# A change to a kernel

A Trainium2 kernel in raw Bass. Each change is traced through the code before it is run; then its result is given, and at the end why.

## The inputs

From the reference program:

~~~python
D_MODEL = 1024
BATCH = 1
SEQ = 2048
DEPTH = 1
DEC_BATCH = 1
DEC_SEQ = 32
PAST_LEN = 128
CHUNK = 64
QBLK = 128
MIX_WIDTH = D_MODEL
MLA_HEADS = 8
MLA_NOPE = 64
MLA_ROPE = 32
MLA_V = 64
Q_LORA = 384
KV_LORA = 256
ROPE_BASE = 10000.0
MLA_OUT = MLA_HEADS * MLA_V
MLA_IN = Q_LORA + KV_LORA + MLA_ROPE
MLA_SCALE = (MLA_NOPE + MLA_ROPE) ** -0.5
RWKV_HEADS = 8
RWKV_N = 64
RWKV_DIM = RWKV_HEADS * RWKV_N
DECAY_LORA = 64
AAA_LORA = 64
GATE_LORA = 128
RWKV_IN = 3 * RWKV_DIM + DECAY_LORA + AAA_LORA + GATE_LORA
IN_WIDTH = MLA_IN + RWKV_IN
N_GROUPS = 4
EXPERTS_PER_GROUP = 8
N_EXPERTS = N_GROUPS * EXPERTS_PER_GROUP
TOP_K = 2
D_EXPERT = 256
MOE_BLK = 256
LN_EPS = 1e-5
RMS_EPS = 1e-6
GN_EPS = 64e-5
NEG_INF = -1e30
DN_ALPHA = (2 * DEPTH) ** 0.25
DN_BETA = (8 * DEPTH) ** -0.25
kernel_name = "hybrid_mla_rwkv7_hmoe_stream_step"
F32 = jnp.float32
~~~

The reference program's inputs, by name, type and shape:

~~~text
x_prompt: float32 [1, 2048, 1024]
x_sample: float32 [1, 32, 1024]
cache_ckv: float32 [1, 1, 128, 256]
cache_kpe: float32 [1, 1, 128, 32]
state_wkv: float32 [1, 1, 8, 64, 64]
state_shift: float32 [1, 1, 1792]
w_in: float32 [1, 1024, 2464]
q_norm_g: float32 [1, 384]
kv_norm_g: float32 [1, 256]
w_uq: float32 [1, 384, 8, 96]
w_ukv: float32 [1, 256, 8, 128]
mu_shift: float32 [1, 1792]
w0: float32 [1, 512]
w2: float32 [1, 64, 512]
a0: float32 [1, 512]
a2: float32 [1, 64, 512]
g2: float32 [1, 128, 512]
k_k: float32 [1, 512]
k_a: float32 [1, 512]
r_k: float32 [1, 8, 64]
lnx_g: float32 [1, 512]
lnx_b: float32 [1, 512]
w_o: float32 [1, 1024, 1024]
ln1_g: float32 [1, 1024]
ln1_b: float32 [1, 1024]
w_gr: float32 [1, 1024, 4]
b_gr: float32 [1, 4]
w_er: float32 [1, 1024, 32]
b_er: float32 [1, 32]
w_eg: float32 [1, 32, 1024, 256]
w_eu: float32 [1, 32, 1024, 256]
w_ed: float32 [1, 32, 256, 1024]
ln2_g: float32 [1, 1024]
ln2_b: float32 [1, 1024]
~~~

## The kernel

This version passes the check below. Parts that the changes do not touch are left out, as marked.

~~~python
from contextlib import ExitStack
import numpy as np
import concourse.bass as bass
from concourse import mybir
F32 = mybir.dt.float32
I32 = mybir.dt.int32
ALU = mybir.AluOpType
ACT = mybir.ActivationFunctionType
AX = mybir.AxisListType
P = 128
D = 1024
SEQ, DEC, PAST = 2048, 32, 128
NT = SEQ // P + 1
TOK = NT * P
H = 8
# ... lines 16 to 23 left out
NG, EPG, FE = 4, 8, 256
NE = NG * EPG
NR = NG + NE
ASSIGN = 2 * (SEQ + DEC)
NBLK = (ASSIGN + NE * (P - 1)) // P
SLOTS = 4
# ... lines 30 to 118 left out
class Steps:
    def __init__(self, nc, ctx, name, names=None):
        self.sem = ctx.enter_context(nc.semaphore(name))
# ... lines 122 to 127 left out
    def whole(self):
        assert self.seen == self.per, (self.name, self.seen, self.per)
        self.seen = 0
    def done(self, turn, name):
        return self.per * (turn + 1) + self.names.index(name) + 1
class Dmas:
    def __init__(self, nc, ctx, name, n, start=0):
        self.sem = ctx.enter_context(nc.semaphore(name))
# ... lines 136 to 155 left out
    def do(self, ins, name):
        self.own.mark(ins, name)
        self.eng.wait_ge(self.own.sem, self.own.done(self.i, name))
# ... lines 159 to 177 left out
def woven(eng, count, a_steps, b_steps, front, back, order):
# ... lines 179 to 193 left out
    with eng.Fori(0, count - 1) as i:
        gens, turns = {}, []
# ... lines 196 to 205 left out
def layered(eng, count, stages, order):
    for _, _, steps, _ in stages:
# ... lines 208 to 210 left out
    def once(i):
        gens, turns = {}, []
# ... lines 213 to 232 left out
def bc(ap, n):
    return ap.unsqueeze(2).to_broadcast([ap.shape[0], ap.shape[1], n])
def bm(ap, n):
    return ap.unsqueeze(1).to_broadcast([ap.shape[0], n, ap.shape[1]])
def mixer(nc, io, scr):
    with ExitStack() as ctx:
        def sb(name, shape, dt=F32):
            return ctx.enter_context(nc.sbuf_tensor("mx_" + name, shape, dt))
# ... lines 241 to 248 left out
        ident = sb("ident", [P, P])
        cst = sb("cst", [P, 7, 64])
# ... lines 251 to 262 left out
        keep, shift0 = first[:, 0:1], first[:, 1:]
# ... lines 264 to 298 left out
        L, T = (sb(name, [P, 8, 64]) for name in "LT")
# ... lines 300 to 311 left out
        ones = sb("ones", [P, P])
# ... lines 313 to 316 left out
        ten, vec, act, pol = B["tensor"], B["vector"], B["scalar"], B["gpsimd"]
        oten, ovec, oact = (Steps(nc, ctx, "heads_" + n) for n in ("tensor", "vector", "scalar"))
        consts = Dmas(nc, ctx, "mx_consts", 13)
        w_part = [ctx.enter_context(nc.semaphore(f"mx_w_part{k}")) for k in range(5)]
        setup = ctx.enter_context(nc.semaphore("mx_setup"))
        passed = ctx.enter_context(nc.semaphore("mx_passed"))
        first_x, first_xT = (ctx.enter_context(nc.semaphore("mx_first_" + n)) for n in ("x", "xT"))
        biases = ctx.enter_context(nc.semaphore("mx_biases"))
        selected = ctx.enter_context(nc.semaphore("mx_selected"))
# ... lines 326 to 332 left out
        block = ctx.enter_context(nc.Block())
# ... lines 334 to 418 left out
        def _(g):
            for buf, val in ((cum, 0.0), (pr, 0.0), (S, 0.0), (ones, 1.0)):
                g.memset(buf[:], val).then_inc(setup, 1)
            g.wait_ge(setup, 4)
            g.wait_ge(consts.sem, consts.done(0))
            g.tensor_tensor(sel[:, 0:32], ident[:, 0:32], ident[:, 32:64], ALU.add).then_inc(selected, 1)
            for k in (2, 3):
                g.wait_ge(selected, k - 1)
                g.tensor_tensor(sel[:, 0:32], sel[:, 0:32], ident[:, 32 * k:32 * k + 32], ALU.add).then_inc(selected, 1)
            g.wait_ge(selected, 3)
            g.tensor_copy(sel[:, 32:48], sel[:, 16:32]).then_inc(selected, 1)
            g.tensor_copy(sel[:, 48:64], sel[:, 0:16]).then_inc(selected, 1)
            def rwkv(t):
                t.w(act, "exp_pos")
                t.w(vec, "u_r")
                t.w0(ten, "y1")
                t.do(g.tensor_tensor(AR[:, :, :, 1, :], halves(u[:, 0:4, :]), ep[:, :, :, 1:65], ALU.mult), "r_hat")
                t.w(vec, "kk_normed")
                t.do(g.tensor_tensor(t1[:], u[:, 0:4, :], kh[:], ALU.mult), "rk")
                t.do(g.tensor_tensor(t1[:], t1[:], bc(rkc, P), ALU.mult), "rkr")
                t.w(vec, "BB1")
                t.do(g.tensor_tensor(U, U, bm(one64[:], 8), ALU.add), "U_start")
                yield
            layered(g, NT, (("b", 1, pol, rwkv),), "")
        @block.scalar
        def _(a):
            a.wait_ge(consts.sem, consts.done(0))
# ... lines 446 to 574 left out
        def _(pe):
            pe.wait_ge(consts.sem, consts.done(0))
# ... lines 577 to 657 left out
            blocks = [(4 * c + q, q, slice(64 * c, 64 * c + 64), hs) for c in range(2) for q, _, hs in heads]
# ... lines 659 to 818 left out
        def _(v):
            v.wait_ge(consts.sem, consts.done(0))
# ... lines 821 to 858 left out
            def rwkv(t):
# ... lines 860 to 921 left out
                def pair(b):
# ... lines 923 to 983 left out
def attention(nc, io, scr):
# ... lines 985 to 990 left out
    def groups(j):
# ... lines 992 to 996 left out
    place = {c: n for n, c in enumerate(chunks)}
# ... lines 998 to 1001 left out
    def ends(n):
        return n == count - 1 or chunks[n + 1][:2] != chunks[n][:2]
    pairs = [(j, g, s) for j in range(NT) for g in range(len(groups(j))) for s in range(groups(j)[g][1])]
# ... lines 1005 to 1049 left out
    with ExitStack() as ctx:
        def sb(name, shape, dt=F32):
            return ctx.enter_context(nc.sbuf_tensor("at_" + name, shape, dt))
        bank = [ctx.enter_context(nc.psum_tensor(f"at_bank{b}", [P, 512], F32)) for b in range(8)]
        ident = sb("ident", [P, P])
# ... lines 1055 to 1065 left out
        ones = sb("ones", [P, 64])
# ... lines 1067 to 1072 left out
        ten, vec, act, pol = (Steps(nc, ctx, "attention_" + n, names) for n, names in (
            ("tensor", ten_names), ("vector", vec_names), ("scalar", act_names), ("gpsimd", pol_names)))
        latents = Dmas(nc, ctx, "at_latents", 10)
        setup = ctx.enter_context(nc.semaphore("at_setup"))
# ... lines 1077 to 1079 left out
        block = ctx.enter_context(nc.Block())
        turns = H // 2
# ... lines 1082 to 1084 left out
        @block.sync
        def _(sp):
            n = SEQ
            lt = scr["ckvT"].rearrange("(c p) n -> p c n", p=P)
# ... lines 1089 to 1091 left out
            for h, r in ((0, slice(NOPE, QK)), (1, slice(32, 64))):
                sp.dma_start(kT[h][r, 0:n], scr["kpeT"][:, 0:n]).then_inc(latents.sem, 16)
                sp.dma_start(kT[h][r, n:n + P], io["past_kpeT"]).then_inc(latents.sem, 16)
                sp.dma_start(kT[h][r, n + P:n + 2 * P], scr["kpeT"][:, n:n + P]).then_inc(latents.sem, 16)
            sp.dma_start(ident[:], io["ident"]).then_inc(latents.sem, 16)
            sp.sem_inc(o_out.sem, 16)
            last_scores = f"S{count - 1}"
            def loads(t, woven_in):
                t.ahead((ten, "V4", -1), (ten, last_scores, -1))
                i = t.i if isinstance(t.i, int) else sp.snap(t.i)
                heads = [bass.ds(2 * t.i + h if isinstance(t.i, int) else sp.snap(t.i * 2 + h), 1) for h in range(2)]
                yield
                t.w0(ten, "V4")
                for h, one in enumerate(heads):
# ... lines 1106 to 1109 left out
                q0, q1 = (scr["qT"][x].rearrange("a d n -> d (a n)") for x in heads)
# ... lines 1111 to 1113 left out
            def stores(t, woven_in):
                t.ahead((vec, last_out, 0))
                rows = bass.ds(t.i * P if isinstance(t.i, int) else sp.snap(t.i * P), P)
                yield
                t.w(vec, last_out)
                o_out.go(sp.dma_start(attnT[rows, :], o_sb[:].rearrange("p a n -> p (a n)")))
            woven(sp, turns, None, None, loads, stores, "abab")
            sp.wait_ge(o_out.sem, o_out.done(turns - 1))
        @block.gpsimd
        def _(g):
            g.memset(sums[:], 0.0).then_inc(setup, 1)
            g.memset(mx[:], -3e38).then_inc(setup, 1)
            g.memset(zero[:], 0.0).then_inc(setup, 1)
            g.memset(ones[:], 1.0).then_inc(setup, 1)
            g.memset(kT[1][0:32, :], 0.0).then_inc(setup, 1)
            g.memset(qT[1][0:32, :], 0.0).then_inc(setup, 1)
            g.wait_ge(setup, 6)
            def turn(t):
                for n in range(count):
                    wd, corner = width(n)
                    if corner:
                        if n >= NP:
                            t.w(ten, f"PT{n - NP}")
                        else:
                            t.w0(ten, f"PT{last_use[n]}")
                        t.mark(g.tensor_tensor(PQ[0:64, n % NP, wd - 64:wd], zero[0:64, :], zero[0:64, :], ALU.add), f"corner{n}")
            engine_loop(g, pol, turns, turn)
        @block.scalar
        def _(a):
# ... lines 1143 to 1174 left out
            engine_loop(a, act, turns, turn)
        @block.tensor
        def _(pe):
            pe.wait_ge(latents.sem, latents.done(0))
            pe.wait_ge(setup, 6)
            def scores(t, n):
                j, h, gi = chunks[n]
                k0 = groups(j)[gi][0]
# ... lines 1183 to 1187 left out
            def transposes(t, n):
# ... lines 1189 to 1194 left out
                for c in range(0, wd, P):
                    rows = min(P, wd - c)
                    ins = pe.transpose(bank[SB + n % TB][0:rows, c:c + P], PQ[:, n % NP, c:c + rows], ident[:, :])
                t.mark(ins, f"PT{n}")
            def values(t):
                for j in range(NT):
                    gs = groups(j)
                    for gi, (k0, k, last) in enumerate(gs):
                        m0, m1 = place[j, 0, gi], place[j, 1, gi]
# ... lines 1204 to 1209 left out
                        for s in range(k):
                            rows = last if s == k - 1 else P
                            end = gi == len(gs) - 1 and s == k - 1
                            for h, m in ((0, m0), (1, m1)):
                                ins = pe.matmul(bank[7][64 * h:64 * h + 64, 0:P], vals[0:rows, k0 + s, 64 * h:64 * h + 64],
                                                PT[0:rows, m % NPT, s, :], start=(gi == 0 and s == 0), stop=end)
# ... lines 1216 to 1218 left out
            def row_rec(t, j):
                t.w(vec, f"rec_wide{j}_1")
                t.mark(pe.transpose(bank[7][:, P:2 * P], wide[:].rearrange("p a n -> p (a n)"), ident[:, :]), f"recT{j}")
# ... lines 1222 to 1257 left out
            engine_loop(pe, ten, turns, turn)
        @block.vector
        def _(v):
            v.wait_ge(setup, 6)
            def maxima(t, n):
# ... lines 1263 to 1266 left out
                if corner:
                    v.tensor_reduce(mx[64:P, 0:1], b[64:P, wd - 64:wd], AX.X, ALU.max)
                    wd -= 64
                elif j == NT - 1:
                    v.tensor_reduce(mx[64:P, 0:1], b[64:P, 0:64], AX.X, ALU.max)
                t.do(v.tensor_reduce(mx[:, 1 + gi:2 + gi], b[:, 0:wd], AX.X, ALU.max), f"max{n}")
                if ends(n):
                    one = nm[:, j, h:h + 1]
                    t.do(v.tensor_reduce(one, mx[:, 0:2 + gi], AX.X, ALU.max, negate=True), f"rowmax{j}_{h}")
                    t.mark(v.tensor_scalar(nms[:, j, h:h + 1], one, SCALE, None, ALU.mult), f"negmax{j}_{h}")
            def row_sum(t, n):
                j, h, gi = chunks[n]
                t.w(act, f"exp{n}")
                t.do(v.tensor_reduce(total[:], sums[:, j, h, 0:2 + gi], AX.X, ALU.add), f"sum{j}_{h}")
# ... lines 1281 to 1286 left out
                t.mark(v.tensor_scalar(wide[:, h, :], ones[:], rec[:, 0:1], None, ALU.mult), f"rec_wide{j}_{h}")
# ... lines 1288 to 1292 left out
            def turn(t):
# ... lines 1294 to 1300 left out
                for n in range(steps + 1):
                    if n + AHEAD < count:
                        maxima(t, n + AHEAD)
                    if sum_names(n):
                        row_sum(t, n - LAG + 1)
                    if n - 1 in row_end:
                        output(t, row_end[n - 1])
                    if n < count:
                        t.w(ten, f"PT{n}")
                        if n >= NPT:
                            j, _, g = chunks[n - NPT]
                            t.w(ten, f"PV{j}_{g}")
                        wd, _ = width(n)
                        full, rest = wd // P, wd % P
                        b = bank[SB + n % TB]
                        ins = v.tensor_copy(PT[:, n % NPT, 0:full, :], b[:, 0:full * P].rearrange("p (a n) -> p a n", a=full))
                        if rest:
                            ins = v.tensor_copy(PT[0:rest, n % NPT, full, :], b[0:rest, full * P:(full + 1) * P])
# ... lines 1319 to 1325 stand in the diff
    with ExitStack() as ctx:
        def sb(name, shape, dt=F32):
            return ctx.enter_context(nc.sbuf_tensor("ro_" + name, shape, dt))
        bank = [ctx.enter_context(nc.psum_tensor(f"ro_bank{b}", [P, 512], F32)) for b in range(8)]
        b4 = [b[:, :].rearrange("p (a n) -> p a n", a=4) for b in bank]
        w_o = sb("w_o", [P, KC, D])
        w_r = sb("w_r", [P, KC, NR])
        rows = sb("rows", [P, 2, D])
        small = sb("small", [P, NR + NG + EPG])
        bias, prio4, prio8 = small[:, 0:NR], small[:, NR:NR + NG], small[:, NR + NG:]
        ident = sb("ident", [P, P])
        eps = sb("eps", [P, 1])
        vcol = sb("vcol", [P, NT])
        mix_a = sb("mix_a", [P, 4, P])
        mix_r = sb("mix_r", [P, 4, P])
        x = sb("x", [P, D])
        r = sb("r", [P, D])
        n = sb("n", [P, D])
        h = sb("h", [P, D])
        ha = sb("ha", [P, D])
        blank = sb("blank", [P, D])
# ... lines 1347 to 1353 left out
        ing = sb("ing", [P, NT, NE])
# ... lines 1355 to 1359 left out
        chosen = ctx.enter_context(nc.semaphore("ro_chosen"))
        exps = ctx.enter_context(nc.semaphore("ro_exps"))
        consts = Dmas(nc, ctx, "ro_consts", 7)
# ... lines 1363 to 1368 left out
        blanked = ctx.enter_context(nc.semaphore("ro_blanked"))
        block = ctx.enter_context(nc.Block())
        @block.sync
        def _(sp):
            for dst, src, k in ((w_o, io["w_o"], KC), (w_r, io["w_r"], KC)):
                sp.dma_start(dst[:], src.rearrange("p (a n) -> p a n", a=k)).then_inc(consts.sem, 16)
            sp.dma_start(rows[:], io["ln1"].rearrange("(o a) n -> o a n", o=1).to_broadcast([P, 2, D])).then_inc(consts.sem, 16)
            sp.dma_start(small[:], io["small"].to_broadcast([P, NR + NG + EPG])).then_inc(consts.sem, 16)
            sp.dma_start(ident[:], io["ident"]).then_inc(consts.sem, 16)
            sp.dma_start(eps[:], io["eps"]).then_inc(consts.sem, 16)
            sp.dma_start(vcol[:], io["vcol"]).then_inc(consts.sem, 16)
# ... lines 1380 to 1382 left out
            for name in ("hx", "acc"):
                blank_out.go(sp.dma_start(scr[name][TOK:TOK + P, :], blank[:]))
            def tile(t):
                static = isinstance(t.i, int)
                return (bass.ds(t.i * P if static else sp.snap(t.i * P), P), bass.ds(t.i if static else sp.snap(t.i), 1))
            def proj(t, woven_in):
# ... lines 1389 to 1392 left out
                mix_in.go(sp.dma_start(mix_r[:], scr["rwT"].rearrange("(c p) n -> p c n", p=P)[:, :, col]))
# ... lines 1394 to 1397 left out
            def route(t, woven_in):
# ... lines 1399 to 1402 left out
                h_out.go(sp.dma_start(scr["hx"][col, :], h[:]))
                t.w(bact, "scaled")
                acc_out.go(sp.dma_start(scr["acc"][col, :], ha[:]))
# ... lines 1406 to 1409 left out
        @block.gpsimd
        def _(g):
            g.memset(blank[:], 0.0).then_inc(blanked, 1)
            g.wait_ge(consts.sem, consts.done(0))
            def proj(t, woven_in):
                t.w(avec, "gain")
                t.w0(bten, "h_T1")
                t.w0(bact, "scaled")
                t.left(h_out)
                t.mark(g.tensor_tensor(h[:], n[:], rows[:, 1, :], ALU.add), "h")
                yield
            woven(g, NT, apol, None, proj, None, "")
        @block.scalar
        def _(a):
            a.wait_ge(consts.sem, consts.done(0))
            def proj(t, woven_in):
                yield
                t.w(avec, "stats")
                t.mark(a.activation(rstd[:], mv[:, 1:2], ACT.Sqrt, bias=eps[:, 0:1]), "root")
                t.w(avec, "shift")
                t.w0(apol, "h")
                t.mark(a.activation(n[:], r[:], ACT.Identity, bias=nmr[:, 0:1], scale=rstd[:, 0:1]), "normed")
            def route(t, woven_in):
                t.w(apol, "h")
                t.left(acc_out)
                t.mark(a.activation(ha[:], h[:], ACT.Copy, scale=ALPHA), "scaled")
                for k in range(2):
                    t.w(bten, f"h_T{k}")
                    t.mark(a.activation(hT[:, 4 * k:4 * k + 4, :], b4[3 + k], ACT.Copy), f"h_T{k}")
                yield
            woven(a, NT, aact, bact, proj, route, "aba")
            a.wait_ge(chosen, 2)
            a.activation(eg[:], eg[:], ACT.Exp).then_inc(exps, 1)
            a.wait_ge(chosen, ROUTE_GAP)
            a.activation(one[:, 4, :], one[:, 3, :], ACT.Exp).then_inc(exps, 1)
        @block.tensor
        def _(pe):
            pe.wait_ge(consts.sem, consts.done(0))
            def half(b, mix, k0, start):
                for k in range(4):
                    ins = pe.matmul(bank[1 + b][:, :], mix[:, k, :], w_o[:, k0 + k, b * 512:(b + 1) * 512],
                                    start=(start and k == 0), stop=(not start and k == 3))
                return ins
            def proj(t, woven_in):
                t.arrived(mix_in)
                t.w0(avec, "residual")
                half(0, mix_r, 4, True)
                t.mark(half(1, mix_r, 4, True), "first_half")
                t.arrived(at_in)
                half(0, mix_a, 0, False)
                yield
                t.mark(half(1, mix_a, 0, False), "out_proj")
                yield
            def route(t, woven_in):
                t.w(apol, "h")
                for k in range(2):
                    for c in range(4):
                        ins = pe.transpose(b4[3 + k][:, c, :], h[:, (4 * k + c) * P:(4 * k + c + 1) * P], ident[:, :])
                    t.mark(ins, f"h_T{k}")
                yield
                t.w(bact, "h_T1")
                t.w0(bvec, "logits")
                for k in range(KC):
                    ins = pe.matmul(bank[5][:, 0:NR], hT[:, k, :], w_r[:, k, :], start=(k == 0), stop=(k == KC - 1))
                t.mark(ins, "logits")
            woven(pe, NT, aten, bten, proj, route, "abab")
        @block.vector
        def _(v):
            v.wait_ge(consts.sem, consts.done(0))
            def proj(t, woven_in):
# ... lines 1480 to 1497 left out
                do(v.tensor_tensor(n[:], n[:], rows[:, 0, :], ALU.mult), "gain")
                yield
            def route(t, woven_in):
                t.w(bten, "logits")
                t.mark(v.tensor_tensor(lgs[:, bass.ds(t.i * NR, NR)], bank[5][:, 0:NR], bias, ALU.add), "logits")
# ... lines 1503 to 1506 left out
            def do(ins):
                count[0] += 1
                ins.then_inc(chosen, 1)
                v.wait_ge(chosen, count[0])
# ... lines 1511 to 1513 left out
            groups, experts_ = lg[:, :, 0:NG], lg[:, :, NG:NR]
            top, first, prob, gap, egap, share = (one[:, k, :] for k in range(6))
            do(v.tensor_reduce(top, groups, AX.X, ALU.max))
            tt(eg[:], groups, bc(top, NG), ALU.subtract)
            tt(ohg[:], groups, bc(top, NG), ALU.is_equal)
            tt(ohg[:], ohg[:], bm(prio4, NT), ALU.mult)
            do(v.tensor_reduce(first, ohg[:], AX.X, ALU.max))
            tt(ohg[:], ohg[:], bc(first, NG), ALU.is_equal)
            v.wait_ge(exps, 1)
            do(v.tensor_reduce(prob, eg[:], AX.X, ALU.add))
# ... lines 1524 to 1526 left out
            do(v.tensor_reduce(ein[:], ing[:].rearrange("p t (g e) -> p t e g", g=NG), AX.X, ALU.add))
            for k, (src, dst) in enumerate(((ein, o1), (e2, o2))):
                m = one[:, 6 + k, :]
                do(v.tensor_reduce(m, src[:], AX.X, ALU.max))
                tt(pr8[:], src[:], bc(m, EPG), ALU.is_equal)
                tt(pr8[:], pr8[:], bm(prio8, NT), ALU.mult)
                do(v.tensor_reduce(first, pr8[:], AX.X, ALU.max))
                tt(dst[:], pr8[:], bc(first, EPG), ALU.is_equal)
                if k == 0:
                    do(v.scalar_tensor_tensor(out=e2[:], in0=o1[:], scalar=-1e30, in1=ein[:], op0=ALU.mult, op1=ALU.add))
            tt(gap, one[:, 7, :], one[:, 6, :], ALU.subtract)
            assert count[0] == ROUTE_GAP, count[0]
            v.wait_ge(exps, 2)
            do(v.tensor_scalar(share, egap, 1.0, None, ALU.add))
            do(v.reciprocal(share, share))
            tt(share, share, prob, ALU.mult)
            do(v.tensor_copy(gate[:, 0:NT], share))
            tt(gate[:, NT:2 * NT], egap, share, ALU.mult)
            tt(ohg[:], ohg[:], bc(vcol[:, :], NG), ALU.mult)
            for k, o in enumerate((o1, o2)):
                out = oh[:, k * NT * NE:(k + 1) * NT * NE]
                tt(out.rearrange("p (t g e) -> p t g e", g=NG, e=EPG),
                   ohg[:].unsqueeze(3).to_broadcast([P, NT, NG, EPG]),
# ... lines 1550 to 1564 stand in the diff
        ident = cst[:, 0, :]
# ... lines 1566 to 1625 stand in the diff
            def do(ins):
# ... lines 1627 to 1643 stand in the diff
                do(v.tensor_tensor(base[:, t + 1, :], base[:, t, :], c, ALU.add))
            b = pb[0][:, 0:SPLIT].rearrange("p (t e) -> p t e", e=NE)
            do(v.tensor_tensor(ranks[:, 0:NT - 1, :], base[:, 0:NT - 1, :], b, ALU.add))
            do(v.tensor_tensor(ranks[:, NT - 1, :], base[:, NT - 1, :], pb[1][:, 0:NE], ALU.add))
# ... lines 1648 to 1654 stand in the diff
            for s in range(2):
                o = oh[:, s * NT * NE:(s + 1) * NT * NE].rearrange("p (t e) -> p t e", e=NE)
                do(v.tensor_tensor(tmp[:], o, ranks[:], ALU.mult))
# ... lines 1658 to 1681 stand in the diff
            return ctx.enter_context(nc.sbuf_tensor("ex_" + name, shape, dt))
        FC = FE // P
        bank = [ctx.enter_context(nc.psum_tensor(f"ex_bank{b}", [P, 512], F32)) for b in range(8)]
        b4 = [b[:, :].rearrange("p (a n) -> p a n", a=4) for b in bank]
        ident = sb("ident", [P, P])
        nought = sb("nought", [P, 1])
        spare = [sb(f"spare{s}", [P, 1]) for s in range(2)]
        spare_y = [sb(f"spare_y{s}", [P, 1]) for s in range(2)]
        dest = [sb(f"dest{s}", [P, 1], I32) for s in range(2)]
        gcol = [sb(f"gcol{s}", [P, 1]) for s in range(2)]
        started = ctx.enter_context(nc.semaphore("ex_started"))
        wg, wu, wd = sb("wg", [P, SLOTS, KC * FE]), sb("wu", [P, SLOTS, KC * FE]), sb("wd", [P, SLOTS, FC * D])
        idx, x, xT, th, hid, hT, y = ([sb(f"{n}{s}", shape, dt) for s in range(2)] for n, shape, dt in (
            ("idx", [P, 1], I32), ("x", [P, D], F32), ("xT", [P, KC, P], F32), ("th", [P, FE], F32),
            ("hid", [P, FE], F32), ("hT", [P, FC, P], F32), ("y", [P, D], F32)))
        A = {n: Steps(nc, ctx, "up_" + n) for n in ("tensor", "vector", "scalar", "gpsimd")}
        B = {n: Steps(nc, ctx, "down_" + n) for n in ("tensor", "scalar", "gpsimd")}
        aten, avec, aact, apol = A["tensor"], A["vector"], A["scalar"], A["gpsimd"]
        bten, bact, bpol = B["tensor"], B["scalar"], B["gpsimd"]
        const = Dmas(nc, ctx, "ex_const", 1)
        w_in = [Dmas(nc, ctx, f"ex_w_in{s}", 3, 1) for s in range(SLOTS)]
        ready = ctx.enter_context(nc.semaphore("ex_weights_ready"))
        x_in = [Dmas(nc, ctx, f"ex_x_in{s}", 1) for s in range(2)]
        y_add = [Dmas(nc, ctx, f"ex_y_add{s}", 1) for s in range(2)]
        block = ctx.enter_context(nc.Block())
        turns = NBLK // 2
        @block.sync
        def _(sp):
            sp.dma_start(ident[:], io["ident"]).then_inc(const.sem, 16)
            for s in range(SLOTS):
                sp.sem_inc(w_in[s].sem, 16 * 3)
            def turn(t):
                ends = [sp.value_load(keep["free_at"][0:1, bass.ds(t.i * SLOTS + s, 1)], min_val=0,
                                      max_val=NBLK) for s in range(SLOTS)]
                free_at = [sp.snap(e * (bten.per // 2) + bten.per) for e in ends]
                es = [bass.ds(sp.snap(t.i * SLOTS + s), 1) for s in range(SLOTS)]
                t.ahead(*[(w_in[(s - 2) % SLOTS], None, -1 if s < 2 else 0) for s in range(SLOTS)])
                for s, e in enumerate(es):
                    t._wait(w_in[(s - 2) % SLOTS], None, -1 if s < 2 else 0)
                    sp.sem_inc(ready, 1)
                    sp.wait_ge(bten.sem, free_at[s])
                    for dst, src, k in ((wg, io["w_eg"], KC), (wu, io["w_eu"], KC), (wd, io["w_ed"], FC)):
                        w_in[s].go(sp.dma_start(dst[:, s, :], src[e].rearrange("a (p k) n -> (a p) (k n)", k=k)))
            engine_loop(sp, None, NE // SLOTS, turn)
            for s in range(SLOTS - 2, SLOTS):
                sp.wait_ge(w_in[s].sem, w_in[s].done(NE // SLOTS - 1))
                sp.sem_inc(ready, 1)
        @block.gpsimd
        def _(g):
# ... lines 1731 to 1734 left out
            def gathers(t):
                for s in range(2):
                    t.w0(aten, f"x_T{s}1")
                    t.do(g.tensor_copy(idx[s][:], keep["tokens"][:, bass.ds(t.i * 2 + s, 1)]), f"idx{s}")
                    g.tensor_tensor(spare[s][:], nought[:], nought[:], ALU.add)
                    x_in[s].go(g.indirect_dma_start(x[s][:], None, scr["hx"],
                                                    bass.IndirectOffsetOnAxis(ap=idx[s][:, 0:1], axis=0)))
            def gates(t):
                for s in range(2):
                    t.w0(bact, f"y{s}")
                    t.mark(g.tensor_copy(gcol[s][:], keep["onehot"][:, bass.ds(t.i * 2 + s, 1)]), f"gate{s}")
            def add(t, s):
# ... lines 1747 to 1750 left out
                t.do(g.tensor_copy(dest[s][:], keep["tokens"][:, bass.ds(t.i * 2 + s, 1)]), f"dest{s}")
                t.w(bact, f"y{s}")
                g.tensor_tensor(spare_y[s][:], nought[:], nought[:], ALU.add)
                y_add[s].go(g.indirect_dma_start(scr["acc"], bass.IndirectOffsetOnAxis(ap=dest[s][:, 0:1], axis=0),
                                                 y[s][:], None, compute_op=ALU.add))
            def turn(i, more):
# ... lines 1757 to 1759 left out
                if more:
                    up = Turn(g, apol, i + 2)
                    gathers(up)
                    apol.whole()
                add(down, 1)
                bpol.whole()
            for i in range(2):
                gathers(Turn(g, apol, i))
                apol.whole()
            turn(0, True)
            with g.Fori(1, turns - 2) as i:
                turn(i, True)
            for i in range(turns - 2, turns):
                turn(i, False)
            for s in range(2):
                g.wait_ge(y_add[s].sem, y_add[s].done(turns - 1))
        @block.scalar
        def _(a):
            def up(t, woven_in):
                for s in range(2):
                    for k in range(2):
                        t.w(aten, f"x_T{s}{k}")
                        t.mark(a.activation(xT[s][:, 4 * k:4 * k + 4, :], b4[2 * s + k], ACT.Copy), f"x_T{s}{k}")
                yield
                for s in range(2):
                    t.w(aten, f"gate{s}")
                    t.w0(avec, f"hidden{s}")
                    t.mark(a.activation(th[s][:], bank[4][:, 0:FE], ACT.Tanh, scale=0.5), f"tanh{s}")
                    yield
            def down(t, woven_in):
                for s in range(2):
                    t.w(bten, f"h_T{s}")
                    t.mark(a.activation(hT[s][:], b4[2][:, 0:FC, :], ACT.Copy), f"h_T{s}")
                    yield
                    t.w(bten, f"down{s}")
                    if s == 0:
                        t.w(bpol, "gate0")
                        t.w0(bpol, "dest1")
                    else:
                        t.w(bpol, "dest0")
                    a.activation(y[s][:, 0:512], bank[6][:, :], ACT.Copy, scale=gcol[s][:, 0:1])
                    t.mark(a.activation(y[s][:, 512:D], bank[7][:, :], ACT.Copy, scale=gcol[s][:, 0:1]), f"y{s}")
                    yield
            woven(a, turns, aact, bact, up, down, "bababba")
        @block.tensor
        def _(pe):
            pe.wait_ge(const.sem, 16)
            def value(name, t, s, top):
                return pe.value_load(keep[name][0:1, bass.ds(t.i * 2 + s, 1)], min_val=0, max_val=top)
            def up(t, woven_in):
                experts_ready = [pe.snap(value("block_expert", t, s, NE - 1) + 3) for s in range(2)]
                slots = [bass.ds(value("slot", t, s, SLOTS - 1), 1) for s in range(2)]
                yield
                for s in range(2):
# ... lines 1814 to 1819 left out
                    for k in range(2):
                        for c in range(4):
                            ins = pe.transpose(b4[2 * s + k][:, c, :], xv[:, 4 * k + c, :], ident[:, :])
                        t.mark(ins, f"x_T{s}{k}")
                yield
                for s in range(2):
                    pe.wait_ge(ready, experts_ready[s])
                    t.w(aact, f"x_T{s}1")
                    for n, (w, name, read) in enumerate(((wg, "gate", "silu"), (wu, "up", "hidden"))):
# ... lines 1829 to 1835 left out
            def down(t, woven_in):
                slots = [bass.ds(value("slot", t, s, SLOTS - 1), 1) for s in range(2)]
                yield
                for s in range(2):
# ... lines 1840 to 1842 left out
                    for m in range(FC):
                        ins = pe.transpose(b4[2][:, m, :], hid[s][:, m:FE:FC], ident[:, :])
# ... lines 1845 to 1848 left out
                    for n in range(2):
                        for m in range(FC):
                            ins = pe.matmul(bank[6 + n][:, :], hT[s][:, m, :], wv[:, m * D + n * 512:m * D + (n + 1) * 512],
# ... lines 1852 to 1854 left out
            woven(pe, turns, aten, bten, up, down, "abbabababaa")
        @block.vector
        def _(v):
            def up(t, woven_in):
                for s in range(2):
                    t.w(aact, f"tanh{s}")
                    t.do(v.scalar_tensor_tensor(out=th[s][:], in0=th[s][:], scalar=1.0, in1=bank[4][:, 0:FE],
                                                op0=ALU.add, op1=ALU.mult), f"silu{s}")
                    t.w(aten, f"up{s}")
                    t.w0(bten, f"h_T{s}")
                    t.mark(v.scalar_tensor_tensor(out=hid[s][:], in0=th[s][:], scalar=0.5, in1=bank[5][:, 0:FE],
                                                  op0=ALU.mult, op1=ALU.mult), f"hidden{s}")
                yield
            woven(v, turns, avec, None, up, None, "")
def combine(nc, io, scr, keep):
    NB = 4
    with ExitStack() as ctx:
        def sb(name, shape, dt=F32):
            return ctx.enter_context(nc.sbuf_tensor("co_" + name, shape, dt))
        rows = sb("rows", [P, 2, D])
        eps = sb("eps", [P, 1])
        r, o = ([sb(f"{name}{k}", [P, D]) for k in range(NB)] for name in ("r", "o"))
# ... lines 1877 to 1879 left out
        rows_in = ctx.enter_context(nc.semaphore("co_rows_in"))
        eps_in = ctx.enter_context(nc.semaphore("co_eps_in"))
        r_in = [ctx.enter_context(nc.semaphore(f"co_r_in{k}")) for k in range(NB)]
        o_out = [ctx.enter_context(nc.semaphore(f"co_o_out{k}")) for k in range(NB)]
        halves, stats, rooted, inverted, centred, gained, done = (
            ctx.enter_context(nc.semaphore("co_" + name)) for name in
            ("halves", "stats", "rooted", "inverted", "centred", "gained", "done"))
        block = ctx.enter_context(nc.Block())
# ... lines 1888 to 1890 left out
        @block.sync
        def _(sp):
            sp.dma_start(eps[:], io["eps"]).then_inc(eps_in, 16)
            for t in range(NT):
                k = t % NB
                if t >= NB:
                    sp.wait_ge(gained, t - NB + 1)
                sp.dma_start(r[k][:], scr["acc"][t * P:(t + 1) * P, :]).then_inc(r_in[k], 16)
        @block.vector
        def _(v):
# ... lines 1901 to 1910 left out
            def apply(t):
# ... lines 1912 to 1915 left out
                v.scalar_tensor_tensor(out=o[k][:], in0=r[k][:], scalar=nmean[k][:, 0:1], in1=rows[:, 0, :], op0=ALU.add,
# ... lines 1917 to 1921 left out
                v.scalar_tensor_tensor(out=o[k][:], in0=o[k][:], scalar=rstd[k][:, 0:1], in1=rows[:, 1, :], op0=ALU.mult,
# ... lines 1923 to 1930 left out
        def _(a):
            ln2 = io["ln2"].rearrange("(o a) n -> o a n", o=1).to_broadcast([P, 2, D])
            a.dma_start(rows[:], ln2).then_inc(rows_in, 16)
            a.wait_ge(eps_in, 16)
            for t in range(NT):
                k = t % NB
                a.wait_ge(stats, t + 1)
                if t >= NB:
                    a.wait_ge(done, t - NB + 1)
                a.activation(rstd[k][:], mv[k][:, 1:2], ACT.Sqrt, bias=eps[:, 0:1]).then_inc(rooted, 1)
                if t >= 1:
                    store(a, t - 1)
            store(a, NT - 1)
            for k in range(NB):
                a.wait_ge(o_out[k], 16 * len(range(k, NT, NB)))
def _shape_constants():
# ... lines 1947 to 1951 left out
    cst = np.stack([head, head / 64.0, k < t, k <= t, k > t, off(1), off(1).T], 1).astype(f).reshape(P, 7 * P)
# ... lines 1953 to 1962 left out
    both = np.stack([np.concatenate([cos, cos], -1), np.concatenate([-sin, sin], -1)], 2)
# ... lines 1964 to 1967 left out
    return dict(cst=cst, levs=levs, rmsw=rms, rope=rope, ident=np.eye(P, dtype=f)), valid
def _by_channel(v):
    return np.moveaxis(v.reshape(v.shape[:-1] + (v.shape[-1] // P, P)), -1, 0)
def _layout(a):
# ... lines 1972 to 1974 left out
    def rows(m):
# ... lines 1976 to 2000 left out
    keep = np.ones((NT, P, 1), f)
# ... lines 2002 to 2019 left out
    before = (np.arange(P)[:, None] < np.arange(P)[None, :]).astype(f)
# ... lines 2021 to 2025 left out
    tok = np.arange(TOK).reshape(NT, P).T
# ... lines 2027 to 2032 left out
def program(nc, io, scr):
    mixer(nc, io, scr)
    attention(nc, io, scr)
    with ExitStack() as ctx:
        def kept(name, cols, dt=F32):
            return ctx.enter_context(nc.sbuf_tensor("kept_" + name, [P, cols], dt))
        keep = dict(onehot=kept("onehot", 2 * NT * NE), gate=kept("gate", 2 * NT), logits=kept("logits", NT * NR),
                    rows=kept("rows", 2 * NT, I32), tokens=kept("tokens", NBLK, I32),
                    block_expert=kept("block_expert", NBLK, I32),
                    slot=kept("slot", NBLK, I32), free_at=kept("free_at", SLOTS + NE, I32))
# ... lines 2043 to 2046 left out
_SCRATCH = dict(kpeT=(ROPE, TOK), ckvT=(KVL, TOK), qT=(H, QK, TOK), rwT=(512, TOK), attn=(TOK, 512), h=(TOK, D),
                table=((NBLK + 2) * P, 1), ys=(NBLK * P, D))
_OUTS = dict(y_out=(TOK, D), ckv_out=(NT, P, KVL), kpe_out=(NT, P, ROPE), edge_out=(NT, P, 2 * NPR),
             state_out=(NT, P, 256))
_SCRATCH_KIND = "Internal"
# ... lines 2052 to 2059 left out
def kernel(**inputs):
# ... lines 2061 to 2063 left out
    io, arrays = {}, {}
    for name, a in _layout(inputs).items():
        arrays["in_" + name] = np.ascontiguousarray(a)
        io[name] = nc.dram_tensor("in_" + name, a.shape, mybir.dt.from_np(a.dtype), kind="ExternalInput").ap()
    for name, shape in _OUTS.items():
        io[name] = nc.dram_tensor("out_" + name, shape, F32, kind="ExternalOutput").ap()
    scr = {name: nc.dram_tensor("scr_" + name, shape, F32, kind=_SCRATCH_KIND).ap() for name, shape in _SCRATCH.items()}
    program(nc, io, scr)
    return _outputs(_run(nc, [arrays], core_ids=[0]).results[0])
~~~

## The check

Each version is built for the chip and then run in the instruction-level simulator with its race detector on. The run must end, and the outputs must be finite and agree with the reference within bounds. A version can fail by a data race, a semaphore race, a deadlock, NaN or inf, wrong values, a read of memory that it has not written, or a refusal by the build. The simulator fills memory that was never written with NaN and refuses most reads of bytes that still belong to an earlier tile.

## Change 1, to the kernel above

~~~diff
--- before.py
+++ after.py
@@ -1319,7 +1319,7 @@
                         t.mark(ins, f"PT{n}")
             engine_loop(v, vec, turns, turn)
 def router(nc, io, scr, keep):
-    for name, shape in (("acc", (TOK + P, D)), ("hx", (TOK + P, D)), ("pairs", ((NBLK + 2) * P, 2))):
+    for name, shape in (("acc", (TOK + P, D)), ("hx", (TOK + P, D))):
         scr[name] = nc.dram_tensor("scr_" + name, shape, F32, kind=_SCRATCH_KIND).ap()
     attnT = transposed_out(scr)
     oh, gate, lgs = keep["onehot"], keep["gate"], keep["logits"]
@@ -1550,15 +1550,17 @@
                    o[:].unsqueeze(2).to_broadcast([P, NT, NG, EPG]), ALU.mult)
 def dispatch(nc, io, scr, keep):
     oh = keep["onehot"]
-    table = scr["pairs"]
     row_gate = oh[:, 0:NBLK]
     with ExitStack() as ctx:
         def sb(name, shape, dt=F32):
             return ctx.enter_context(nc.sbuf_tensor("di_" + name, shape, dt))
         KB = SEQ // P + 1
-        ps = ctx.enter_context(nc.psum_tensor("di_ps", [P, 512], F32))
+        NA = 2 * NT
         SPLIT = (NT - 1) * NE
+        PARTS = ((0, 9), (9, 18), (18, 26), (26, NA))
         pb = [ctx.enter_context(nc.psum_tensor(f"di_pb{b}", [P, 512], F32)) for b in range(4)]
+        rows = ctx.enter_context(nc.psum_tensor("di_rows", [P, 512], F32))
+        turned = ctx.enter_context(nc.psum_tensor("di_turned", [P, 512], F32))
         nums = sb("nums", [P, KB + NBLK])
         cols = sb("cols", [P, 3, NT])
         cst = sb("cst", [P, 3, P])
@@ -1566,60 +1568,54 @@
         both = sb("both", [P, NT * NE])
         base = sb("base", [P, NT + 1, NE])
         ranks = sb("ranks", [P, NT, NE])
-        ones = sb("ones", [P, NE])
+        ones = sb("ones", [P, P])
+        up = sb("up", [P, P])
         cmp1 = sb("cmp1", [P, NE, KB])
-        cmp2 = sb("cmp2", [P, NBLK, NE])
+        past = sb("past", [P, NE])
         blocks = sb("blocks", [P, NE])
         ends = sb("ends", [P, NE])
         starts = sb("starts", [P, NE])
-        be, be4 = sb("be", [P, NBLK]), sb("be4", [P, NBLK])
+        bcol = sb("bcol", [P, 2, 32])
         tmp = sb("tmp", [P, NT, NE])
         dest = sb("dest", [P, 2, NT])
-        desti = sb("desti", [P, 2 * NT], I32)
-        blank = sb("blank", [NBLK + 2, P, 2])
-        row_ones = sb("row_ones", [NBLK + 2, P])
-        pair = sb("pair", [P, 2 * NT, 2])
-        tok = sb("tok", [NBLK, P, 2])
+        which, within = sb("which", [P, NA]), sb("within", [P, NA])
+        token = sb("token", [P, NA])
+        at_row = sb("at_row", [P, NA, P])
+        at_block = sb("at_block", [P, NA, NBLK])
+        pair = sb("pair", [P, NA, 2, NBLK])
         vec = ctx.enter_context(nc.semaphore("di_vec"))
         consts = ctx.enter_context(nc.semaphore("di_consts"))
-        cleared = ctx.enter_context(nc.semaphore("di_cleared"))
-        scattered = ctx.enter_context(nc.semaphore("di_scattered"))
-        tok_in = ctx.enter_context(nc.semaphore("di_tok_in"))
+        summed = ctx.enter_context(nc.semaphore("di_summed"))
         counted = ctx.enter_context(nc.semaphore("di_counted"))
-        turned = ctx.enter_context(nc.semaphore("di_turned"))
-        BLANKS, SUMMED = 3, 5
-        DEST = NT + 23
+        marked = ctx.enter_context(nc.semaphore("di_marked"))
+        placed = ctx.enter_context(nc.semaphore("di_placed"))
+        columns = ctx.enter_context(nc.semaphore("di_columns"))
+        turns = ctx.enter_context(nc.semaphore("di_turns"))
         block = ctx.enter_context(nc.Block())
         @block.sync
         def _(sp):
+            sp.dma_start(cst[:], io["cst3"].rearrange("p (a n) -> p a n", a=3)).then_inc(consts, 16)
             sp.dma_start(nums[:], io["nums"].to_broadcast([P, KB + NBLK])).then_inc(consts, 16)
             sp.dma_start(cols[:], io["cols"].rearrange("p (a n) -> p a n", a=3)).then_inc(consts, 16)
-            sp.dma_start(cst[:], io["cst3"].rearrange("p (a n) -> p a n", a=3)).then_inc(consts, 16)
-            sp.wait_ge(vec, BLANKS)
-            sp.dma_start(table.rearrange("(b p) o -> b p o", p=P), blank[:]).then_inc(cleared, 16)
-            sp.wait_ge(scattered, 16 * 2 * NT)
-            sp.dma_start(tok[:], table[0:NBLK * P].rearrange("(b p) o -> b p o", p=P)).then_inc(tok_in, 16)
-            sp.wait_ge(tok_in, 16)
-        @block.gpsimd
-        def _(g):
-            g.wait_ge(cleared, 16)
-            g.wait_ge(vec, DEST)
-            for n in range(2 * NT):
-                g.indirect_dma_start(table, bass.IndirectOffsetOnAxis(ap=desti[:, n:n + 1], axis=0),
-                                     pair[:, n, :], None).then_inc(scattered, 16)
-            g.wait_ge(scattered, 16 * 2 * NT)
+            sp.wait_ge(consts, 48)
         @block.tensor
         def _(pe):
             pe.wait_ge(consts, 48)
-            pe.wait_ge(vec, SUMMED)
+            pe.wait_ge(summed, 1)
             for k in range(2):
                 pe.matmul(pb[2 * k][:, 0:SPLIT], cst[:, 1 + k, :], both[:, 0:SPLIT], start=True, stop=True)
                 ins = pe.matmul(pb[2 * k + 1][:, 0:NE], cst[:, 1 + k, :], both[:, SPLIT:], start=True, stop=True)
             ins.then_inc(counted, 1)
-            pe.wait_ge(tok_in, 16)
+            for k, (n0, n1) in enumerate(PARTS):
+                pe.wait_ge(marked, k + 1)
+                for n in range(n0, n1):
+                    ins = pe.matmul(rows[:, 0:2 * NBLK], at_row[:, n, :], pair[:, n].rearrange("p a n -> p (a n)"),
+                                    start=(n == 0), stop=(n == NA - 1))
+            ins.then_inc(placed, 1)
+            pe.wait_ge(columns, 1)
             for k in range(2):
-                ins = pe.transpose(ps[:, k * NBLK:(k + 1) * NBLK], tok[:, :, k], ident[0:NBLK, 0:NBLK])
-            ins.then_inc(turned, 1)
+                ins = pe.matmul(turned[0:32, k * P:k * P + P], bcol[:, k, :], ident, start=True, stop=True)
+            ins.then_inc(turns, 1)
         @block.vector
         def _(v):
             n = [0]
@@ -1627,17 +1623,14 @@
                 n[0] += 1
                 ins.then_inc(vec, 1)
                 v.wait_ge(vec, n[0])
-            do(v.memset(row_ones[:], 1.0))
-            do(v.memset(blank[:], 0.0))
-            do(v.tensor_tensor_scan(blank[:, :, 0], row_ones[:], row_ones[:], float(TOK - 1), ALU.mult, ALU.add))
-            assert n[0] == BLANKS, n[0]
+            v.tensor_tensor(both[:], oh[:, 0:NT * NE], oh[:, NT * NE:], ALU.add).then_inc(summed, 1)
             do(v.memset(ones[:], 1.0))
-            do(v.tensor_tensor(both[:], oh[:, 0:NT * NE], oh[:, NT * NE:], ALU.add))
-            assert n[0] == SUMMED, n[0]
+            do(v.memset(bcol[:], 0.0))
+            do(v.tensor_tensor_scan(up[:], ones[:], ones[:], -1.0, ALU.mult, ALU.add))
             do(v.memset(base[:, 0, :], 0.0))
             v.wait_ge(consts, 48)
-            do(v.tensor_copy(pair[:, :, 0].rearrange("p (s t) -> p s t", s=2), bm(cols[:, 0, :], 2)))
-            do(v.tensor_copy(pair[:, :, 1], keep["gate"][:]))
+            do(v.tensor_scalar(token[:].rearrange("p (s t) -> p s t", s=2), bm(cols[:, 0, :], 2), -float(TOK - 1), None,
+                               ALU.add))
             v.wait_ge(counted, 1)
             for t in range(NT):
                 c = pb[2][:, t * NE:(t + 1) * NE] if t < NT - 1 else pb[3][:, 0:NE]
@@ -1648,7 +1641,7 @@
             counts = base[:, NT, :]
             do(v.tensor_tensor(cmp1[:], bc(counts, KB), bm(nums[:, 0:KB], NE), ALU.is_gt))
             do(v.tensor_reduce(blocks[:], cmp1[:], AX.X, ALU.add))
-            do(v.tensor_tensor_scan(ends[:], ones[:], blocks[:], 0.0, ALU.mult, ALU.add))
+            do(v.tensor_tensor_scan(ends[:], ones[:, 0:NE], blocks[:], 0.0, ALU.mult, ALU.add))
             do(v.tensor_tensor(starts[:], ends[:], blocks[:], ALU.subtract))
             do(v.tensor_scalar(starts[:], starts[:], float(P), None, ALU.mult))
             do(v.tensor_tensor(ranks[:], ranks[:], bm(starts[:], NT), ALU.add))
@@ -1658,24 +1651,35 @@
                 do(v.tensor_reduce(dest[:, s, :], tmp[:], AX.X, ALU.add))
             do(v.tensor_tensor(dest[:], dest[:], bm(cols[:, 1, :], 2), ALU.add))
             do(v.tensor_scalar(dest[:, 1, NT - 1:NT], dest[:, 1, NT - 1:NT], cols[:, 2, 0:1], None, ALU.add))
-            do(v.tensor_copy(desti[:], dest[:].rearrange("p a n -> p (a n)")))
-            assert n[0] == DEST, n[0]
-            do(v.tensor_tensor(cmp2[:], bm(ends[:], NBLK), bc(nums[:, KB:KB + NBLK], NE), ALU.is_le))
-            do(v.tensor_reduce(be[:], cmp2[:], AX.X, ALU.add))
-            do(v.tensor_scalar(be[:], be[:], float(NE - 1), None, ALU.min))
-            do(v.tensor_copy(keep["block_expert"][:], be[:]))
-            v.tensor_scalar(be4[:], be[:], float(P // SLOTS), None, ALU.mult)
+            def whole(out, x, by):
+                do(v.tensor_scalar(out, x, 1.0 / by, -0.5 + 0.5 / by, ALU.mult, ALU.add))
+                do(v.tensor_scalar(out, out, 2.0 ** 23, None, ALU.add))
+                do(v.tensor_scalar(out, out, -2.0 ** 23, None, ALU.add))
+            place = dest[:].rearrange("p s t -> p (s t)")
+            whole(which[:], place, P)
+            do(v.scalar_tensor_tensor(out=within[:], in0=which[:], scalar=-float(P), in1=place, op0=ALU.mult, op1=ALU.add))
+            gate = keep["gate"]
+            for n0, n1 in PARTS:
+                k = n1 - n0
+                v.tensor_tensor(at_row[:, n0:n1, :], bc(within[:, n0:n1], P), bm(up[:], k), ALU.is_equal)
+                do(v.tensor_tensor(at_block[:, n0:n1, :], bc(which[:, n0:n1], NBLK), bm(up[:, 0:NBLK], k), ALU.is_equal))
+                do(v.tensor_tensor(pair[:, n0:n1, 0, :], at_block[:, n0:n1, :], bc(token[:, n0:n1], NBLK), ALU.mult))
+                v.tensor_tensor(pair[:, n0:n1, 1, :], at_block[:, n0:n1, :], bc(gate[:, n0:n1], NBLK),
+                                ALU.mult).then_inc(marked, 1)
+            do(v.tensor_scalar(past[:], ends[:], cols[:, 0, 0:1], None, ALU.is_le))
+            do(v.tensor_reduce(bcol[:, 0, 0:1], past[:], AX.X, ALU.add))
+            do(v.tensor_scalar(bcol[:, 0, 0:1], bcol[:, 0, 0:1], float(NE - 1), None, ALU.min))
+            whole(bcol[:, 1, 0:1], bcol[:, 0, 0:1], SLOTS)
+            v.scalar_tensor_tensor(out=bcol[:, 1, 0:1], in0=bcol[:, 1, 0:1], scalar=-float(SLOTS), in1=bcol[:, 0, 0:1],
+                                   op0=ALU.mult, op1=ALU.add).then_inc(columns, 1)
+            v.tensor_copy(keep["free_at"][:, SLOTS:SLOTS + NE], ends[:])
             do(v.memset(keep["free_at"][:, 0:SLOTS], 0))
-            groups = NE // SLOTS - 1
-            do(v.tensor_tensor(cmp2[:, :, 0:groups], bc(be4[:], groups), bm(nums[:, 1:1 + groups], NBLK), ALU.is_ge))
-            do(v.tensor_reduce(be4[:], cmp2[:, :, 0:groups], AX.X, ALU.add))
-            do(v.scalar_tensor_tensor(out=be4[:], in0=be4[:], scalar=-float(SLOTS), in1=be[:], op0=ALU.mult,
-                                      op1=ALU.add))
-            do(v.tensor_copy(keep["slot"][:], be4[:]))
-            do(v.tensor_copy(keep["free_at"][:, SLOTS:SLOTS + NE], ends[:]))
-            v.wait_ge(turned, 1)
-            do(v.tensor_copy(keep["tokens"][:], ps[:, 0:NBLK]))
-            do(v.tensor_copy(row_gate, ps[:, NBLK:2 * NBLK]))
+            v.wait_ge(placed, 1)
+            v.tensor_scalar(keep["tokens"][:], rows[:, 0:NBLK], float(TOK - 1), None, ALU.add)
+            do(v.tensor_copy(row_gate, rows[:, NBLK:2 * NBLK]))
+            v.wait_ge(turns, 1)
+            v.tensor_copy(keep["block_expert"][0:1, :], turned[0:1, 0:NBLK])
+            do(v.tensor_copy(keep["slot"][0:1, :], turned[0:1, P:P + NBLK]))
 def experts(nc, io, scr, keep):
     with ExitStack() as ctx:
         def sb(name, shape, dt=F32):
~~~

### Trace

1. Hunks, in order.
- Router: drops DRAM `pairs`; `acc` and `hx` stay.
- Dispatch allocations: `table`, `ps`, `desti`, `blank`, `tok` and others go. PSUM `rows` and `turned`, and SBUF `up`, `past`, `bcol`, `which`, `within`, `token`, `at_row`, `at_block`, `pair` come. New semaphores are `summed`, `marked`, `placed`, `columns`, `turns`.
- Sync loads three constants. The gpsimd scatter block is removed.
- Tensor: 34 accumulating matmuls into `rows`, two into `turned`.
- Vector head: `both`, `ones`, `bcol`, `up`, `token`. The `ends` scan takes `ones[:, 0:NE]`.
- Vector tail: `whole` computes block and slot numbers, then indicator tensors, `bcol`, and the copies into `keep`.

2. Sizes. ASSIGN = 2*2080 = 4160, so NBLK = (4160 + 32*127)//128 = 8224//128 = 64. NT = 17, NA = 34, TOK = 2176. PSUM needs four `pb` banks plus `rows` and `turned`, six of eight. `rows[:, 0:128]` is 512 bytes and `turned` uses 256 columns, each inside one bank. The large new SBUF tiles are 17408 bytes (`at_row`), 8704 (`at_block`) and 17408 (`pair`) per partition. The complete total cannot be formed, but the printed dispatch tiles are far below the limit.

3. Removed waits. `cleared`, `scattered`, `tok_in` and the old `turned` semaphore lose their increments. Do any waits remain? The new sync block waits only for `consts` 48, met by three DMAs of 16. The tensor block waits for `summed`, `marked`, `placed`'s predecessors and `columns`, all with printed producers. The name `turned` is now a PSUM tensor and the semaphore is `turns`. No deadlock appears.

4. Tensor handshake. `summed` comes from the instruction that writes `both`, before the first count matmul. The parts (0,9), (9,18), (18,26), (26,34) cover 34 columns. The last write of each part, `pair[..., 1, :]`, increments `marked`, so k=0 waits for 1 and k=3 for 4. `at_row` has no increment of its own, but precedes `at_block`, whose `do` waits, on the same Vector queue. The Trainium skill's PSUM page calls that queue strict FIFO, and the two `do` waits between give completions of later instructions. `rows` starts with start=True at n=0 and stops at n=33; it has one group in its own bank. The two `turned` groups both start in one bank, but each is a single matmul, so clearing the other's written bits loses no sum. Vector reads `rows` after `placed` while TensorE may write `turned`, a different bank.

5. Initial scan. `up` starts from -1 and adds 1 per column: 0, 1, through 127. `bcol` is all zeroed before its column 0 is written, so the 32-column stationary operand is wholly defined. In `turned`, output row 0, column n is `bcol[n, k, 0]`. The experts' printed reads of `block_expert` and `slot` use row `0:1`, so writing only that row suffices for them.

6. Operands. Vector instructions reading `rows` or `turned` have one PSUM input and write SBUF. The matmuls have K=128 and write partitions starting at 0. `at_row` as stationary is [128,128]; `pair[:, n]` flattens to 128 moving columns. No illegal operand is seen.

7. Does `whole` return the integer quotient? First trip, by = 128: `x * 1/128 - 0.5 + 0.5/128`.
- x = 200 gives 1.0664. Adding 2^23 lands where fp32 spacing is 1, and subtracting gives 1. Correct.
- x = 4159 gives about 31.996, which becomes 32. The quotient must be 32, since 32*128 = 4096. Correct.
- x = 127 gives 0.4961, which becomes 0. Correct.
- x = 0 gives -0.49609375. Adding 2^23 gives 8388607.50390625, which is below 2^23, where fp32 spacing is 0.5. It is stored as 8388607.5. `do(v.tensor_scalar(out, out, -2.0 ** 23, None, ALU.add))` then gives -0.5, not 0.
The constant 2^23 is sure to round to whole numbers only for a nonnegative input. The Trainium skill's Vector page states fp32 internal compute, and `which` is itself fp32, so the half survives.

8. Extent in `which`. r/128 - 0.49609 is below -0.25 for r = 0 to 31. Those 32 places of block 0 get `which` = -0.5. `at_block` compares with 0..63, so none matches. `rows` receives zero for places 0..31. They read as token 0 + 2175 with gate 0, so their expert contributions vanish. Are places 0..31 used? The ranks start from `base[:, 0, :] = 0` and `starts` of the first expert is 0, so block 0 fills from place 0. The constant `cols[:, 1]` is built in omitted lines, but the removed code read its table from row 0 with the same `dest`. Wrong arithmetic follows from this part alone.

9. Second use, by = 4: x/4 - 0.375. Expert 1 gives -0.125, and 8388607.875 rounds to 8388608, giving 0, correct. Expert 3 gives 0.375, then 0. Expert 4 gives 0.625, then 1. Expert 0 gives -0.375: 8388607.625 rounds to 8388607.5, giving -0.5. The last instruction computes -4 * -0.5 + 0 = 2. The slot of every expert 0 block is therefore 2 instead of 0. Block 0 has be = 0 whenever expert 0 has any assignment: `past` counts ends <= 0. With 4160 assignments over 32 experts, about 130 each, that is expected.

10. What orders a read of slot 2 for expert 0? TensorE takes the slot by `value("slot", ...)` and waits `pe.wait_ge(ready, experts_ready[s])`, with value 0 + 3 = 3. On sync, s=0 raises `ready` to 1 and issues slot 0's loads; s=1 raises it to 2 and issues slot 1's. At s=2 the wait is for `w_in[0]`, then `sp.sem_inc(ready, 1)` makes 3. Only afterwards does sync issue the `wg`, `wu`, `wd` loads into slot 2. `ready` = 3 therefore proves that slot 0 has landed and says nothing about slot 2.

11. Does `sp.wait_ge(bten.sem, free_at[s])` put the slot 2 load after TensorE's read? The first four free values are 0, so the wait is for `bten.per`. `done(0, name)` is `per + index + 1`, so the count before any turn 0 down step is `per`. The wait needs no down step, and the read of `wg` belongs to `up`. Nothing printed orders TensorE's read of `wg[:, 2, :]` with the DMA write of the same bytes. The Trainium skill's DMA page says only the full completion count shows data landed, and no such wait covers slot 2 here.

12. Remaining places. The `free_at` copy is followed by waited instructions. `row_gate` overwrites `oh` after its printed reads. `keep["tokens"]` is written before `row_gate` on the same queue. These do not come before the fault.

13. Ranking. The `-0.5` result is certain. It loses 32 assignments. It also sends expert 0 to slot 2, whose load is issued just after the count that releases TensorE, a race met during the run. Slot 2 may hold never-written bytes, which would surface as NaN or an unwritten read; what earlier buffers left there cannot be formed. The forecast is a data race between TensorE's weight read and the slot 2 load, with wrong values behind it.

Verdict before the run: it fails with a data race (chance of passing: 4 in 100).

### Result

The version read memory that it had not written, or went out of bounds.

~~~text
RuntimeError: Attempt to read data for sbuf tensor ex_wg (id: 162) accessed memory that's potentially conflicting with
  - di_at_row (line 1556, 
~~~

## Trying a fix

Steps 8 to 10 hold: `whole` yields -0.5, so expert 0 reads slot 2 after `ready` reaches 3. The read of `ex_wg` (id 162) then meets bytes still of `di_at_row`, allocated at line 1556, dispatch's `sb`; the message is cut there. The repair must round negative inputs too.

~~~diff
--- before.py
+++ after.py
@@ -1654,6 +1654,6 @@
             def whole(out, x, by):
                 do(v.tensor_scalar(out, x, 1.0 / by, -0.5 + 0.5 / by, ALU.mult, ALU.add))
-                do(v.tensor_scalar(out, out, 2.0 ** 23, None, ALU.add))
-                do(v.tensor_scalar(out, out, -2.0 ** 23, None, ALU.add))
+                do(v.tensor_scalar(out, out, 1.5 * 2.0 ** 23, None, ALU.add))
+                do(v.tensor_scalar(out, out, -1.5 * 2.0 ** 23, None, ALU.add))
             place = dest[:].rearrange("p s t -> p (s t)")
             whole(which[:], place, P)
~~~

Around 1.5 * 2^23 the fp32 spacing is 1 on both sides, so -0.496 and -0.375 round to 0 and no input is a tie. Expert 0 gets slot 0 and places 0 to 31 match block 0. Counts and space stay the same. The remaining risk is that empty places now all name token 2175 within one scatter; their gate is 0 and row 2175 is likely padding, so only a uniqueness check or an omitted reader should object. Chance of passing: 88 in 100.

The patched version stopped with an error in the simulator.

~~~text
ValueError: indirect scatter repeats destination indices within one instruction (index: positions) {2175: [3, 4, 5, 6, 7, 8, 9, 10, 11, 12, 13, 14, 15, 16, 17, 18, 19, 20, 21, 22, 23, 24, 25, 26, 27, 28, 29, 30, 31, 32, 33, 34, 35, 36, 37, 38, 39, 40, 41, 42, 43, 44, 45, 46, 47, 48, 49, 50, 51, 52, 53, 54, 55, 56, 57, 58, 59, 60, 61, 62, 63, 64, 65, 66, 67, 68, 69, 70, 71, 72, 73, 74, 75, 76, 77, 78, 79, 80, 81, 82, 83, 84, 85, 86, 87, 88, 89, 90, 91, 92, 93, 94, 95, 96, 97, 98, 99, 100, 101, 102, 103, 104, 105, 106, 107, 108, 109, 110, 111, 112, 113, 114, 115, 116, 117, 118, 119, 120, 121, 122, 123, 124, 125, 126, 127]} with compute_op=add: trn2 combines the initial value with ONE of those positions' data, not all of them; destination indices must be unique within an indirect DMA
~~~

### A second try, on top of the first

The first fault is gone, and a second one that it hid now shows. The message names index 2175 at positions 3 to 127 of one scatter with compute_op=add. An empty place adds nothing in `rows`, and `keep["tokens"]` is `rows[:, 0:NBLK]` plus TOK - 1, so every empty place reads 2175. A block with three filled places thus repeats it 125 times. The removed `tensor_tensor_scan` into `blank` began at TOK - 1 and gave place p the row TOK + p; the change's constant lost that. The Trainium skill's DMA page also requires unique indices. A repair can give place p the row TOK + p, as before the change, without moving filled places. Storing token - TOK - `within` and adding TOK plus the partition's number to `rows` does both; `cols[:, 0, 0:1]` likely holds that number, as `past` takes it.

~~~diff
--- before.py
+++ after.py
@@ -1630,5 +1630,5 @@
             do(v.memset(base[:, 0, :], 0.0))
             v.wait_ge(consts, 48)
-            do(v.tensor_scalar(token[:].rearrange("p (s t) -> p s t", s=2), bm(cols[:, 0, :], 2), -float(TOK - 1), None,
+            do(v.tensor_scalar(token[:].rearrange("p (s t) -> p s t", s=2), bm(cols[:, 0, :], 2), -float(TOK), None,
                                ALU.add))
             v.wait_ge(counted, 1)
@@ -1659,4 +1659,5 @@
             whole(which[:], place, P)
             do(v.scalar_tensor_tensor(out=within[:], in0=which[:], scalar=-float(P), in1=place, op0=ALU.mult, op1=ALU.add))
+            do(v.tensor_tensor(token[:], token[:], within[:], ALU.subtract))
             gate = keep["gate"]
             for n0, n1 in PARTS:
@@ -1676,5 +1677,5 @@
             do(v.memset(keep["free_at"][:, 0:SLOTS], 0))
             v.wait_ge(placed, 1)
-            v.tensor_scalar(keep["tokens"][:], rows[:, 0:NBLK], float(TOK - 1), None, ALU.add)
+            v.tensor_scalar(keep["tokens"][:], rows[:, 0:NBLK], cols[:, 0, 0:1], float(TOK), ALU.add, ALU.add)
             do(v.tensor_copy(row_gate, rows[:, NBLK:2 * NBLK]))
             v.wait_ge(turns, 1)
~~~

A filled place p holds token - TOK - p and comes back as its token; an empty one gives 2176 + p, unique in its block and at most 2303, inside the TOK + P rows that the router clears. All values are whole and small, so fp32 keeps them. The added step is waited before `pair` reads `token`, and no asserted count remains in dispatch. The open risks are the omitted layout of `cols` and a later fault in experts. Chance of passing: 88 in 100.

The patched version passed the check.

The pass confirms both repairs together and keeps the change; the first had removed the early read, but no run tested the token edits one by one. Nothing was run on a chip. The patch cures both faults and gives up only one added waited Vector step. It guessed at the layout of `cols`. The last forecast's "TOK + P rows that the router clears" is wrong: its printed stores clear only `[TOK:TOK + P, :]`.

## Why change 1 failed

Rounding by adding and subtracting 2^23 is sure to give whole numbers only while the sum stays at or above 2^23; below it fp32 keeps halves. And `ready` covers a slot only if the slot number is the one whose loads were counted. Before the change, the slot came from whole-number comparisons and the places from `desti`, so no offset could go negative. That the slot read was 2 is inferred, since the message prints no slot.

The second fault has its own rule, as the message puts it: with compute_op=add, the destination indices of one indirect scatter must be unique. The removed table gave each place of a block its own spare row.

A chip would be harmed by the first fault (not run): the DMA page says only the full completion count shows landed data, and no such wait covers slot 2. The lost assignments are wrong arithmetic anyway. The repeated index would break the uniqueness rule there too, but its gates are 0, so its addends are zero and the numbers would likely not change.

The trace in hindsight. The cause was reached in steps 7 to 11, but step 13 chose the wrong first report. It wrote that "Slot 2 may hold never-written bytes" and then ranked the data race above that. The printed code allowed the early read: when `ready` becomes 3, sync has not yet issued the first load of slot 2, and `wg` is a new tensor with no other printed writer. The stated check refuses most reads of bytes still owned by an earlier tile. That refusal needs only the early read, not a racing pair with the later DMA write.

Step 4's acceptance of `at_row` without its own increment stands: the patched version keeps those lines and passes. Step 8 gave an empty place token 2175 without comparing it with the removed scan, and so did not see the repeated scatter index. The first try's forecast did name that repeat as the remaining risk, yet its patch left it in place. The numbers in steps 7 to 9 recount correctly.

To carry over. When rounding is done by adding and subtracting a power of two in fp32, try the smallest input after the offset: a negative input puts the sum below 2^23, where halves are kept. If the result picks a buffer, compare the wait used with that buffer's first write, and call an early first read an unwritten read. When a table's blank rows are removed, check what index an empty place now gets, and whether one scatter repeats it.
